# A change to a kernel

A Trainium2 kernel in Tile. Each change is traced through the code before it is run; then its result is given, and at the end why.

## The inputs

From the reference program:

~~~python
D_MODEL = 1024
BATCH = 1
SEQ = 512
DEPTH = 2
CHUNK = 64
D_MIX = D_MODEL
GLA_DV = 96
GLA_DK = 48
GLA_WIDTH = 3 * D_MODEL // 8
GLA_HEADS = GLA_WIDTH // GLA_DV
GLA_KEY_WIDTH = GLA_HEADS * GLA_DK
GLA_GATE_RANK = 16
GLA_GATE_TAU = 16.0
CONV_WIDTH = D_MODEL // 4
CONV_KERNEL = 31
ATT_HEAD_DIM = 64
ATT_WIDTH = 3 * D_MODEL // 8
ATT_HEADS = ATT_WIDTH // ATT_HEAD_DIM
ATT_LEFT_CHUNKS = 8
ATT_BAND_CHUNKS = ATT_LEFT_CHUNKS + 1
ATT_BAND = ATT_BAND_CHUNKS * CHUNK
MAX_REL_DIST = 128
N_REL = 2 * MAX_REL_DIST + 1
D_FF = 4 * D_MODEL
EPS = 1e-6
NEG_INF = -1e30
IN_SIZES = (
    GLA_KEY_WIDTH,
    GLA_KEY_WIDTH,
    GLA_WIDTH,
    GLA_WIDTH,
    GLA_GATE_RANK,
    2 * CONV_WIDTH,
    ATT_WIDTH,
    ATT_WIDTH,
    ATT_WIDTH,
)
D_IN = int(sum(IN_SIZES))
IN_SPLITS = [int(s) for s in np.cumsum(IN_SIZES)[:-1]]
kernel_name = "hybrid_gla_conformer_chunkattn_encoder"
_first_inputs = setup_inputs
_narrow_inputs = setup_inputs
~~~

The reference program's inputs, by name, type and shape:

~~~text
x: float32 [1, 512, 1024]
norm_mix: float32 [2, 1024]
w_in: float32 [2, 1024, 2832]
w_gla_gate: float32 [2, 16, 192]
b_gla_gate: float32 [2, 192]
gla_norm: float32 [2, 384]
w_dw: float32 [2, 31, 256]
b_dw: float32 [2, 256]
conv_ln_g: float32 [2, 256]
conv_ln_b: float32 [2, 256]
rel_bias: float32 [2, 6, 257]
w_out: float32 [2, 1024, 1024]
norm_ffn: float32 [2, 1024]
w_up: float32 [2, 1024, 4096]
w_down: float32 [2, 4096, 1024]
norm_final: float32 [1024]
~~~

## The kernel

This version passes the check below.

~~~python
from contextlib import ExitStack, nullcontext
import concourse.bass as bass
import concourse.tile as tile
from concourse import mybir
from concourse._compat import with_exitstack
F32 = mybir.dt.float32
F32R = mybir.dt.float32r
AF = mybir.ActivationFunctionType
ALU = mybir.AluOpType
AX = mybir.AxisListType
P = 128
DM = 1024
T = 512
NT = T // P
KT = DM // P
DEPTH = 2
CHUNK = 64
NCH = T // CHUNK
GH, GDK, GDV = 4, 48, 96
GP = 64
GTAU = 16.0
CW, CK = 256, 31
AH, AD = 6, 64
FF = 4 * DM
EPS = 1e-6
NEG = -1e30
MAXREL = 128
N_IN, N_UP = 9, 32
OUT_K = ((5, 6, 3, 4), (7, 0, 1, 2))
CHA = 192 + 288
CHB = 96 + 384
CHC = 384
NC3 = 3 * P
PAIRS0 = ((0, "vv"), (2, "pp"), (4, "pp"), (6, "pp"))
PAIRS1 = ((0, "v"), (1, "v"), (2, "pp"), (4, "vv"), (6, "pv"))
GRAIN = 2
SBUFS, BBUFS, RAWBUFS, HIBUFS = 50, 4, 3, 4
SNBUFS, PSBUFS = 5, 4
LAG = 1
PACE = (
    (0, 0, 0.2),
    (0, 0, 0.5),
    (0.4, 0, 0.4),
    (0.2, 0, 0.45),
    (0.42, 0, 0.45),
    (0.5, 0.45, 0.2),
    (0.62, 1.0, 0.4),
    (0.45, 0.65),
)
NWARM = 8
C_NM, C_NF, C_DW, C_BD, C_LG, C_LB, NCOL = 0, 8, 16, 78, 80, 82, 84
K_ID, K_TRI, K_IND, K_QS, NK = 0, 128, 256, 258, 259
@with_exitstack
def encoder_kernel(
    ctx: ExitStack,
    tc: tile.TileContext,
    xT: bass.AP,
    wc: bass.AP,
    wo: bass.AP,
    wm: bass.AP,
    wta: bass.AP,
    wtb: bass.AP,
    wtc: bass.AP,
    cols_d: bass.AP,
    wgate: bass.AP,
    gnorm: bass.AP,
    relx: bass.AP,
    nfin: bass.AP,
    consts: bass.AP,
    out: bass.AP,
):
    nc = tc.nc
    cp = ctx.enter_context(tc.tile_pool(name="cp", bufs=1))
    wp = ctx.enter_context(tc.tile_pool(name="wp", bufs=1))
    sp = ctx.enter_context(tc.tile_pool(name="sp", bufs=1))
    pp = ctx.enter_context(tc.tile_pool(name="pp", bufs=1, space=bass.MemoryType.PSUM))
    def s_tile(name, dt=F32):
        return sp.tile([P, T], dt, tag="s", bufs=SBUFS, name=name)
    def small(shape, name):
        return sp.tile(shape, F32, tag="sm", bufs=24, name=name)
    def mm_ps(name):
        return pp.tile([P, T], F32, tag="mm", bufs=3, name=name)
    def aux_ps(name):
        return pp.tile([P, T], F32, tag="aux", bufs=5, name=name)
    hT = [cp.tile([P, T], F32, name=f"hT{k}") for k in range(KT)]
    kc = cp.tile([P, NK], F32, name="kc")
    ones = cp.tile([P, P], F32, name="ones")
    ones_r = cp.tile([P, P], F32R, name="ones_r")
    tri_r = cp.tile([P, P], F32R, name="tri_r")
    nf = cp.tile([P, KT], F32, name="nf")
    eps = cp.tile([P, 1], F32, name="eps")
    ksp = [cp.tile([P, 2, GH, GP], F32, name=f"ksp{i}") for i in range(2)]
    hp = [cp.tile([P, CK - 1 + T], F32, name=f"hp{i}") for i in range(2)]
    ident = kc[:, K_ID : K_ID + P]
    tri = kc[:, K_TRI : K_TRI + P]
    ind = kc[:, K_IND : K_IND + 2]
    qsc = kc[:, K_QS : K_QS + 1]
    ahead = [False]
    def prep(src, n, name):
        raw = wp.tile([P, n], F32, tag="wraw", bufs=RAWBUFS, name=f"r_{name}")
        hi = wp.tile([P, n], F32R, tag="whi", bufs=HIBUFS, name=f"h_{name}")
        lo = wp.tile([P, n], F32R, tag="wlo", bufs=HIBUFS, name=f"l_{name}")
        with tc.high_priority() if ahead[0] else nullcontext():
            nc.sync.dma_start(out=raw, in_=src)
            nc.scalar.copy(out=hi, in_=raw)
            nc.vector.tensor_tensor(out=lo, in0=raw, in1=hi.bitcast(F32), op=ALU.subtract)
        return hi, lo
    def split(full, name):
        hi = s_tile(f"{name}h", F32R)
        lo = s_tile(f"{name}l", F32R)
        nc.scalar.copy(out=hi, in_=full)
        nc.vector.tensor_tensor(out=lo, in0=full, in1=hi.bitcast(F32), op=ALU.subtract)
        return hi, lo
    def spread(ps, w, full, name):
        hi, lo = split(full, name)
        nc.tensor.matmul(out=ps, lhsT=w, rhs=hi, start=True, stop=False)
        nc.tensor.matmul(out=ps, lhsT=w, rhs=lo, start=False, stop=True)
    def scaled_split(kt, gcol, name):
        hi = s_tile(f"{name}h", F32R)
        lo = s_tile(f"{name}l", F32R)
        nc.scalar.activation(out=hi, in_=hT[kt], func=AF.Copy, scale=gcol)
        nc.vector.scalar_tensor_tensor(
            out=lo, in0=hT[kt], scalar=gcol, in1=hi.bitcast(F32), op0=ALU.mult, op1=ALU.subtract
        )
        return hi, lo
    def add_square(kt, ss, name):
        if kt == 0:
            nc.scalar.activation(out=ss, in_=hT[kt], func=AF.Square)
        else:
            sq = s_tile(f"{name}sq")
            nc.scalar.activation(out=sq, in_=hT[kt], func=AF.Square)
            nc.vector.tensor_tensor(out=ss, in0=ss, in1=sq, op=ALU.add)
    def group(ps, w, x, kts, first, last, m=P, cols=slice(0, T)):
        hi, lo = w
        n = len(kts)
        for i, kt in enumerate(kts):
            xh, xl = (a[:, cols] for a in x[kt])
            sl = slice(i * m, (i + 1) * m)
            nc.tensor.matmul(out=ps, lhsT=hi[:, sl], rhs=xh, start=first and i == 0, stop=False)
            nc.tensor.matmul(out=ps, lhsT=hi[:, sl], rhs=xl, start=False, stop=False)
            nc.tensor.matmul(out=ps, lhsT=lo[:, sl], rhs=xh, start=False, stop=last and i == n - 1)
    def col_sums(src, name, w=ones):
        pc = aux_ps(f"{name}pc")
        for j in range(NT):
            nc.tensor.matmul(
                out=pc[:, j : j + 1], lhsT=src[:, j * P : (j + 1) * P], rhs=w[:, 0:1],
                start=True, stop=True,
            )
        return pc[:, 0:NT]
    def rsqrt(n, name, alloc=None, v=None, ps=None, scale=1.0):
        names = ("y", "t", "r") if ps is None else ("y", "t", "r", "v")
        y, t, r, *rest = (
            (alloc(f"{name}{i}") if alloc else small([P, n], f"{name}{i}"))[:, 0:n] for i in names
        )
        if v is None:
            v = rest[0]
            nc.scalar.activation(out=t, in_=ps, func=AF.Ln, scale=scale, bias=eps)
            nc.vector.tensor_scalar(
                out=v, in0=ps, scalar1=scale, scalar2=EPS, op0=ALU.mult, op1=ALU.add
            )
        else:
            nc.scalar.activation(out=t, in_=v, func=AF.Ln)
        nc.scalar.activation(out=y, in_=t, func=AF.Exp, scale=-0.5)
        nc.vector.scalar_tensor_tensor(out=r, in0=y, scalar=-0.5, in1=y, op0=ALU.mult, op1=ALU.mult)
        nc.vector.tensor_tensor(out=r, in0=r, in1=v, op=ALU.mult)
        nc.vector.scalar_tensor_tensor(out=r, in0=r, scalar=1.5, in1=y, op0=ALU.add, op1=ALU.mult)
        return r
    def bcast(c, name):
        dg = s_tile(f"{name}dg")
        for j in range(NT):
            nc.vector.tensor_scalar(
                out=dg[:, j * P : (j + 1) * P], in0=ident, scalar1=c[:, j : j + 1],
                scalar2=None, op0=ALU.mult,
            )
        pb = aux_ps(f"{name}pb")
        nc.tensor.matmul(out=pb, lhsT=ones, rhs=dg, start=True, stop=True)
        return pb
    def bcast_sb(c, name):
        pb = bcast(c, name)
        rb = s_tile(f"{name}rb")
        nc.scalar.copy(out=rb, in_=pb)
        return rb
    def log_sigmoid(z, n, name):
        t = s_tile(f"{name}t")
        nc.scalar.activation(out=t[:, :n], in_=z, func=AF.Abs)
        nc.scalar.activation(out=t[:, :n], in_=t[:, :n], func=AF.Exp, scale=-1.0)
        nc.scalar.activation(out=t[:, :n], in_=t[:, :n], func=AF.Ln, bias=1.0)
        ls = s_tile(f"{name}ls")
        nc.vector.scalar_tensor_tensor(
            out=ls[:, :n], in0=z, scalar=0.0, in1=t[:, :n], op0=ALU.min, op1=ALU.subtract
        )
        return ls
    def sigmoid(z, n, name):
        ls = log_sigmoid(z, n, name)
        nc.scalar.activation(out=ls[:, :n], in_=ls[:, :n], func=AF.Exp)
        return ls
    class Steps:
        def __init__(self, gen):
            self.gen, self.due = gen, 0.0
        def go(self, n):
            self.due += n
            while self.due >= 1.0:
                self.due -= 1.0
                next(self.gen, None)
        def finish(self):
            for _ in self.gen:
                pass
    def products_us(n):
        return n * T * 3 / 2400.0
    nc.scalar.preload_act_table_set("natural_log_exp_and_others")
    nc.vector.memset(ones, 1.0)
    nc.vector.memset(eps, EPS)
    nc.vector.tensor_copy(out=ones_r, in_=ones)
    warm = aux_ps("warm")
    for i in range(NWARM):
        nc.tensor.matmul(out=warm[:, 0:P], lhsT=ones, rhs=ones, start=i == 0, stop=i == NWARM - 1)
    for i in range(2):
        nc.gpsimd.memset(ksp[i], 0.0)
        nc.gpsimd.memset(hp[i][:, 0 : CK - 1], 0.0)
    halves = (slice(0, T // 2), slice(T // 2, T))
    def final_norm(ss, c):
        n = T // 2
        nm_ = f"nf{c.start}"
        sq = s_tile(f"{nm_}sq")
        nc.scalar.activation(out=sq[:, c], in_=hT[KT - 1][:, c], func=AF.Square)
        pb = aux_ps(f"{nm_}pb")
        nc.tensor.matmul(out=pb[:, 0:n], lhsT=ones, rhs=ss[:, c], start=True, stop=False)
        nc.tensor.matmul(out=pb[:, 0:n], lhsT=ones, rhs=sq[:, c], start=False, stop=True)
        return rsqrt(n, nm_, s_tile, ps=pb[:, 0:n], scale=1.0 / DM)
    def final_scale(r, c, pairs):
        n = T // 2
        nm_ = f"nf{c.start}"
        for m0, engines in pairs:
            k = len(engines)
            o = s_tile(f"{nm_}o{m0}")
            for i in range(k):
                m = m0 + i
                oi = o[:, i * n : (i + 1) * n]
                if engines[i] == "p":
                    hn = s_tile(f"{nm_}h{m}")
                    nc.scalar.activation(
                        out=hn[:, 0:n], in_=hT[m][:, c], func=AF.Copy, scale=nf[:, m : m + 1]
                    )
                    nc.gpsimd.tensor_tensor(out=oi, in0=hn[:, 0:n], in1=r, op=ALU.mult)
                else:
                    nc.vector.scalar_tensor_tensor(
                        out=oi, in0=hT[m][:, c], scalar=nf[:, m : m + 1], in1=r,
                        op0=ALU.mult, op1=ALU.mult,
                    )
            nc.sync.dma_start(
                out=out[m0 : m0 + k, :, c].rearrange("m p t -> p m t"),
                in_=o[:, 0 : k * n].rearrange("p (m t) -> p m t", t=n),
            )
    x = [None] * KT
    ss = None
    rf = []
    for l in range(DEPTH):
        cl = cp.tile([P, NCOL], F32, name=f"cl{l}")
        if l > 0:
            nc.sync.dma_start(out=cl, in_=cols_d[l])
        wg = cp.tile([P, GH * GP], F32, name=f"wg{l}")
        gn = cp.tile([P, GH * GDV], F32, name=f"gn{l}")
        if l == 0:
            ss = s_tile("ss0")
        def w_tile(i):
            return prep(wm[l, i], KT * P, f"w{l}_{i}")
        def in_group(i, alloc=mm_ps):
            w = w_tile(i)
            ps = alloc(f"in{l}_{i}")
            group(ps, w, x, range(KT), True, True)
            return ps
        def in_pieces(i, done, alloc=mm_ps):
            w = w_tile(i)
            ps = alloc(f"in{l}_{i}")
            for k in range(0, KT, GRAIN):
                wk = tuple(a[:, k * P : (k + GRAIN) * P] for a in w)
                group(ps, wk, x, range(k, k + GRAIN), k == 0, k + GRAIN == KT)
                if k + GRAIN < KT:
                    yield products_us(GRAIN)
            done(ps)
            yield products_us(GRAIN)
        psb = [mm_ps(f"cv{l}_{c}") for c in range(3)]
        k = 0
        for n in (1, 1, 2, 2, 2):
            if l == 0:
                for i in range(n):
                    nc.sync.dma_start(out=hT[k + i], in_=xT[k + i])
                if k == 0:
                    nc.sync.dma_start(out=cl, in_=cols_d[l])
            w = prep(wc[l, :, k * NC3 : (k + n) * NC3], n * NC3, f"wc{l}_{k}")
            for i in range(n):
                kt = k + i
                if l == 0:
                    x[kt] = scaled_split(kt, cl[:, C_NM + kt : C_NM + kt + 1], f"x0_{kt}")
                    add_square(kt, ss, f"s0_{kt}")
                for c in range(3):
                    wk = tuple(a[:, i * NC3 + c * P : i * NC3 + (c + 1) * P] for a in w)
                    group(psb[c], wk, x[kt : kt + 1], [0], kt == 0, kt == KT - 1)
            k += n
        if l == 0:
            nc.sync.dma_start(out=kc, in_=consts)
            nc.sync.dma_start(out=nf, in_=nfin)
            nc.vector.tensor_copy(out=tri_r, in_=tri)
        nc.sync.dma_start(out=wg, in_=wgate[l])
        nc.sync.dma_start(out=gn, in_=gnorm[l : l + 1, :].broadcast_to([P, GH * GDV]))
        rc = rsqrt(NT, f"n1_{l}", ps=col_sums(ss, f"n1_{l}"), scale=1.0 / DM)
        psb.append(in_group(0, aux_ps))
        ahead[0] = True
        rb = bcast_sb(rc, f"n1_{l}")
        sg = []
        for c in range(2):
            b_s = s_tile(f"cb{l}_{c}")
            nc.vector.tensor_tensor(out=b_s, in0=psb[c], in1=rb, op=ALU.mult)
            sg.append(sigmoid(b_s, T, f"cs{l}_{c}"))
        for c in range(2):
            psa = psb[2 + c]
            a_s = s_tile(f"ca{l}_{c}")
            nc.vector.tensor_tensor(out=a_s, in0=psa, in1=rb, op=ALU.mult)
            nc.vector.tensor_tensor(out=hp[c][:, CK - 1 :], in0=a_s, in1=sg[c], op=ALU.mult)
        mix = [None] * KT
        def conv_steps():
            acc = [s_tile(f"acc{l}_{c}") for c in range(2)]
            def weight(c, j):
                return cl[:, C_DW + c * CK + j : C_DW + c * CK + j + 1]
            def tap(c, j):
                nc.vector.scalar_tensor_tensor(
                    out=acc[c], in0=hp[c][:, j : j + T], scalar=weight(c, j), in1=acc[c],
                    op0=ALU.mult, op1=ALU.add,
                )
            for c in range(2):
                nc.scalar.activation(
                    out=acc[c], in_=hp[c][:, 0:T], func=AF.Identity, scale=weight(c, 0),
                    bias=cl[:, C_BD + c : C_BD + c + 1],
                )
            for j in range(1, CK):
                for c in range(2):
                    tap(c, j)
                yield True
            sm = s_tile(f"lns{l}")
            nc.vector.tensor_tensor(out=sm, in0=acc[0], in1=acc[1], op=ALU.add)
            pm = aux_ps(f"lnm{l}")
            spread(pm, ones_r, sm, f"lnm{l}")
            yield True
            sq = []
            for c in range(2):
                nc.vector.scalar_tensor_tensor(
                    out=acc[c], in0=pm, scalar=-1.0 / CW, in1=acc[c], op0=ALU.mult, op1=ALU.add
                )
                q = s_tile(f"lnq{l}_{c}")
                nc.scalar.activation(out=q, in_=acc[c], func=AF.Square)
                sq.append(q)
            nc.vector.tensor_tensor(out=sq[0], in0=sq[0], in1=sq[1], op=ALU.add)
            yield True
            pv = aux_ps(f"lnp{l}")
            spread(pv, ones_r, sq[0], f"lnv{l}")
            rr = rsqrt(T, f"ln{l}", s_tile, ps=pv, scale=1.0 / CW)
            yield True
            for c in range(2):
                z = acc[c]
                nc.vector.scalar_tensor_tensor(
                    out=z, in0=z, scalar=cl[:, C_LG + c : C_LG + c + 1], in1=rr,
                    op0=ALU.mult, op1=ALU.mult,
                )
                nc.vector.tensor_scalar(
                    out=z, in0=z, scalar1=cl[:, C_LB + c : C_LB + c + 1], scalar2=None, op0=ALU.add
                )
                s = sigmoid(z, T, f"sw{l}_{c}")
                nc.vector.tensor_tensor(out=s, in0=z, in1=s, op=ALU.mult)
                mix[3 + c] = split(s, f"mc{l}_{c}")
                yield True
        conv = Steps(conv_steps())
        g_s = [s_tile(f"gg{l}_{t}") for t in range(NT)]
        v_s = [s_tile(f"gv{l}_{t}") for t in range(NT)]
        av = [s_tile(f"av{l}_{t}") for t in range(NT)]
        gates = [None] * NT
        qT = [None, None]
        gmx = []
        def gla_query(i, ps):
            q = s_tile(f"gq{l}_{i}")
            if i == 0:
                nc.gpsimd.memset(q[32:64], 1.0)
                parts = (slice(0, GDK), slice(64, P))
            else:
                parts = (slice(0, P),)
            for pr in parts:
                nc.vector.scalar_tensor_tensor(
                    out=q[pr], in0=ps[pr], scalar=qsc[pr], in1=rb[pr], op0=ALU.mult, op1=ALU.mult
                )
            qT[i] = q
        def token_group(wt, n, name, evac):
            ws = [prep(wt[l, i], 2 * n, f"{name}{l}_{i}") for i in range(4)]
            for t in range(NT):
                ps = mm_ps(f"{name}{l}p{t}")
                ts = slice(t * P, (t + 1) * P)
                for kt in range(KT):
                    hi, lo = (a[:, (kt % 2) * n : (kt % 2 + 1) * n] for a in ws[kt // 2])
                    xh, xl = x[kt]
                    nc.tensor.matmul(out=ps[:, :n], lhsT=xh[:, ts], rhs=hi, start=kt == 0, stop=False)
                    nc.tensor.matmul(out=ps[:, :n], lhsT=xh[:, ts], rhs=lo, start=False, stop=False)
                    nc.tensor.matmul(out=ps[:, :n], lhsT=xl[:, ts], rhs=hi, start=False, stop=kt == KT - 1)
                    if kt == KT - 1:
                        evac(t, ps)
                    if (kt + 1) % GRAIN == 0:
                        yield products_us(GRAIN) * n / T
        def scaled(out, in_, t):
            nc.scalar.activation(out=out, in_=in_, func=AF.Copy, scale=rc[:, t : t + 1])
        def evac_a(t, ps):
            scaled(
                ksp[t // 2][:, t % 2, :, 0:GDK], ps[:, 0:192].rearrange("p (h d) -> p h d", d=GDK), t
            )
            scaled(v_s[t][:, 0:288], ps[:, 192:480], t)
        def evac_b(t, ps):
            scaled(v_s[t][:, 288:384], ps[:, 0:96], t)
            scaled(av[t][:, 0:384], ps[:, 96:480], t)
        def evac_c(t, ps):
            scaled(g_s[t][:, 0:384], ps[:, 0:384], t)
            s = sigmoid(g_s[t][:, 0:384], 384, f"gs{l}_{t}")
            nc.gpsimd.tensor_tensor(out=s[:, 0:384], in0=s[:, 0:384], in1=g_s[t][:, 0:384], op=ALU.mult)
            gates[t] = s
        def gla_gates(kd, decs):
            ls = []
            for i in range(2):
                pz = aux_ps(f"gz{l}_{i}")
                for j in range(2):
                    t = 2 * i + j
                    nc.tensor.matmul(
                        out=pz[:, j * 256 : (j + 1) * 256], lhsT=qT[0][:, t * P : (t + 1) * P],
                        rhs=wg, start=True, stop=True,
                    )
                a = log_sigmoid(pz, T, f"gl{l}_{i}")
                px = aux_ps(f"gx{l}_{i}")
                spread(px, tri_r, a, f"gxs{l}_{i}")
                e = s_tile(f"ge{l}_{i}")
                nc.scalar.activation(out=e, in_=px, func=AF.Exp, scale=1.0 / GTAU)
                nc.vector.tensor_tensor(
                    out=e, in0=e, in1=ksp[i].rearrange("p a h d -> p (a h d)"), op=ALU.mult
                )
                kd.append(e)
                ls.append(a)
                yield True
            pe_ = aux_ps(f"gn{l}")
            for t in range(NT):
                if t == 2:
                    yield True
                for pr in range(2):
                    o0 = (t % 2) * 256 + pr * P
                    nc.tensor.matmul(
                        out=pe_[:, pr * NCH + 2 * t : pr * NCH + 2 * t + 2],
                        lhsT=ls[t // 2][:, o0 : o0 + P], rhs=ind, start=True, stop=True,
                    )
            dec = small([P, 2 * NCH], f"dec{l}")
            nc.scalar.activation(out=dec, in_=pe_[:, 0 : 2 * NCH], func=AF.Exp, scale=1.0 / GTAU)
            decs.append(dec)
            yield True
        def gla_states(kd, dec, o_s):
            prev = None
            for t in range(NT):
                sts = []
                for h in range(2):
                    n = 2 * t + h
                    rows = slice(h * CHUNK, (h + 1) * CHUNK)
                    pk = aux_ps(f"kv{l}_{n}")
                    for pr in range(2):
                        for hh in range(2):
                            hd = 2 * pr + hh
                            o0 = (t % 2) * 256 + hd * GP
                            nc.tensor.matmul(
                                out=pk[hh * GP : (hh + 1) * GP, pr * GDV : (pr + 1) * GDV],
                                lhsT=kd[t // 2][rows, o0 : o0 + GP],
                                rhs=v_s[t][rows, hd * GDV : (hd + 1) * GDV], start=True, stop=True,
                            )
                    cur = sp.tile([P, 2 * GDV], F32, tag="st", bufs=4, name=f"st{l}_{n}")
                    if n == 0:
                        nc.vector.tensor_copy(out=cur, in_=pk[:, 0 : 2 * GDV])
                    else:
                        for pr in range(2):
                            cc = slice(pr * GDV, (pr + 1) * GDV)
                            nc.vector.scalar_tensor_tensor(
                                out=cur[:, cc], in0=prev[:, cc],
                                scalar=dec[:, pr * NCH + n : pr * NCH + n + 1], in1=pk[:, cc],
                                op0=ALU.mult, op1=ALU.add,
                            )
                    prev = cur
                    sts.append(cur)
                    yield True
                o = s_tile(f"os{l}_{t}")
                ov = o[:, 0:384].rearrange("p (a b d) -> p a b d", b=2, d=GDV)
                for hh in range(2):
                    rr = slice(hh * GP, (hh + 1) * GP)
                    po = aux_ps(f"go{l}_{t}_{hh}")
                    for pr in range(2):
                        for h in range(2):
                            n = 2 * t + h
                            nc.tensor.matmul(
                                out=po[h * CHUNK : (h + 1) * CHUNK, pr * GDV : (pr + 1) * GDV],
                                lhsT=qT[pr][rr, n * CHUNK : (n + 1) * CHUNK],
                                rhs=sts[h][rr, pr * GDV : (pr + 1) * GDV], start=True, stop=True,
                            )
                    nc.scalar.copy(
                        out=ov[:, :, hh, :],
                        in_=po[:, 0 : 2 * GDV].rearrange("p (a d) -> p a d", d=GDV),
                    )
                o_s.append(o)
                yield True
                sq = s_tile(f"oq{l}_{t}")
                nc.scalar.activation(out=sq[:, 0:384], in_=o[:, 0:384], func=AF.Square)
                vs = small([P, GH], f"ov{l}_{t}")
                nc.vector.reduce_sum(
                    out=vs, in_=sq[:, 0:384].rearrange("p (h d) -> p h d", d=GDV), axis=AX.X
                )
                nc.vector.tensor_scalar(
                    out=vs, in0=vs, scalar1=1.0 / GDV, scalar2=EPS, op0=ALU.mult, op1=ALU.add
                )
                r = rsqrt(GH, f"on{l}_{t}", v=vs)
                for g in range(GH):
                    gc = slice(g * GDV, (g + 1) * GDV)
                    nc.vector.scalar_tensor_tensor(
                        out=o[:, gc], in0=o[:, gc], scalar=r[:, g : g + 1], in1=gn[:, gc],
                        op0=ALU.mult, op1=ALU.mult,
                    )
                yield True
        def gla_out(o_s, t):
            o = o_s[t]
            nc.vector.tensor_tensor(
                out=o[:, 0:384], in0=o[:, 0:384], in1=gates[t][:, 0:384], op=ALU.mult
            )
            pt = aux_ps(f"ot{l}_{t}")
            for f in range(3):
                nc.tensor.transpose(
                    out=pt[:, f * P : (f + 1) * P], in_=o[:, f * P : (f + 1) * P], identity=ident
                )
            ts = slice(t * P, (t + 1) * P)
            if t == 0:
                gmx.extend(
                    tuple(s_tile(f"gm{l}_{f}{i}", F32R) for i in range(2)) for f in range(3)
                )
            for f, (hi, lo) in enumerate(gmx):
                src = pt[:, f * P : (f + 1) * P]
                nc.scalar.copy(out=hi[:, ts], in_=src)
                nc.vector.tensor_tensor(
                    out=lo[:, ts], in0=src, in1=hi.bitcast(F32)[:, ts], op=ALU.subtract
                )
        biases = [[] for _ in range(3)]
        def load_bias(pr):
            for s in range(2):
                h = 2 * pr + s
                b = sp.tile([P, T], F32, tag="bias", bufs=BBUFS, name=f"ab{l}_{h}")
                nc.sync.dma_start(out=b, in_=relx[l, h])
                nc.gpsimd.memset(b[0:CHUNK, T - CHUNK : T], NEG)
                biases[pr].append(b)
        def att_evac(pr, i, ps):
            name = f"{l}_{pr}_{i}"
            s = s_tile(f"aq{name}")
            nc.vector.scalar_tensor_tensor(
                out=s, in0=ps, scalar=AD ** -0.5 if i == 0 else 1.0, in1=rb,
                op0=ALU.mult, op1=ALU.mult,
            )
            qk[pr].append(split(s, f"qk{name}"))
        def att_pair(pr, qk):
            (qh, ql), (kh, kl) = qk
            po = aux_ps(f"ao{l}_{pr}")
            bias = biases[pr]
            probs, pts = {}, {}
            def scores(i):
                nk = max((i + 1) * P, 2 * P)
                qc = slice(i * P, (i + 1) * P)
                pss = [aux_ps(f"sc{l}_{2 * pr + s}_{i}") for s in range(2)]
                for t, (q, k) in enumerate(((qh, kh), (ql, kh), (qh, kl))):
                    for s in range(2):
                        rows = slice(s * AD, (s + 1) * AD)
                        nc.tensor.matmul(
                            out=pss[s][:, 0:nk], lhsT=q[rows, qc], rhs=k[rows, 0:nk],
                            start=t == 0, stop=t == 2,
                        )
                return pss
            def softmax(i, s, psc):
                n = (i + 1) * P
                nm_ = f"{l}_{2 * pr + s}_{i}"
                sn = sp.tile([P, T], F32, tag="sn", bufs=SNBUFS, name=f"sn{nm_}")
                mx = small([P, 1], f"mx{nm_}")
                nc.vector.tensor_tensor_reduce(
                    out=sn[:, 0:n], in0=psc[:, 0:n], in1=bias[s][:, T - n : T], scale=-1.0,
                    scalar=3.0e38, op0=ALU.add, op1=ALU.min, accum_out=mx,
                )
                sm = small([P, 1], f"su{nm_}")
                nc.scalar.activation(
                    out=sn[:, 0:n], in_=sn[:, 0:n], func=AF.Exp, scale=-1.0, bias=mx, accum_out=sm
                )
                ri = small([P, 1], f"ri{nm_}")
                nc.vector.reciprocal(out=ri, in_=sm)
                nc.scalar.activation(out=sn[:, 0:n], in_=sn[:, 0:n], func=AF.Copy, scale=ri)
                probs[i, s] = sn
            def turn(i, s):
                n = (i + 1) * P
                nm_ = f"{l}_{2 * pr + s}_{i}"
                sn = probs[i, s]
                pt = aux_ps(f"pt{nm_}")
                for j in range(i + 1):
                    nc.tensor.transpose(
                        out=pt[:, j * P : (j + 1) * P], in_=sn[:, j * P : (j + 1) * P], identity=ident
                    )
                p_ = sp.tile([P, T], F32, tag="ps", bufs=PSBUFS, name=f"ps{nm_}")
                nc.scalar.copy(out=p_[:, 0:n], in_=pt[:, 0:n])
                pts[i, s] = p_
            def values(i):
                for j in range(i + 1):
                    for s in range(2):
                        h = 2 * pr + s
                        nc.tensor.matmul(
                            out=po[s * AD : (s + 1) * AD, i * P : (i + 1) * P],
                            lhsT=av[j][:, h * AD : (h + 1) * AD],
                            rhs=pts[i, s][:, j * P : (j + 1) * P],
                            start=j == 0, stop=j == i,
                        )
            for idx in range(NT + LAG + 1):
                if idx < NT:
                    pss = scores(idx)
                    for s in range(2):
                        softmax(idx, s, pss[s])
                    yield True
                if 0 <= idx - LAG < NT:
                    for s in range(2):
                        turn(idx - LAG, s)
                    yield True
                if 0 <= idx - LAG - 1 < NT:
                    values(idx - LAG - 1)
                    yield True
            mix[5 + pr] = split(po, f"ma{l}_{pr}")
        qk = [[] for _ in range(3)]
        o_s = []
        def qk_into(pr):
            load_bias(pr)
            for i in range(2):
                yield from in_pieces(
                    3 + 2 * pr + i, lambda ps: att_evac(pr, i, ps), aux_ps if pr == 0 else mm_ps
                )
        def gla_queries():
            for i in range(2):
                yield from in_pieces(1 + i, lambda ps: gla_query(i, ps))
        def att_steps():
            for pr in range(3):
                yield from att_pair(pr, qk[pr])
        def gla_steps():
            kd, decs = [], []
            yield from gla_gates(kd, decs)
            yield from gla_states(kd, decs[0], o_s)
            for t in range(NT):
                gla_out(o_s, t)
                yield True
            for f in range(3):
                mix[f] = gmx[f]
        x2 = [None] * KT
        ss = s_tile(f"ss2_{l}")
        def out_proj(part):
            n = KT // 2
            for m in range(KT):
                if m % 2 == 0:
                    w2 = prep(wo[l, part, m // 2], 2 * n * P, f"wo{l}_{part}_{m}")
                w = tuple(a[:, (m % 2) * n * P : (m % 2 + 1) * n * P] for a in w2)
                ps = mm_ps(f"op{l}_{part}_{m}")
                for i in range(0, n, GRAIN):
                    wk = tuple(a[:, i * P : (i + GRAIN) * P] for a in w)
                    group(ps, wk, mix, OUT_K[part][i : i + GRAIN], i == 0, i + GRAIN == n)
                    if i + GRAIN < n:
                        yield products_us(GRAIN)
                nc.vector.tensor_tensor(out=hT[m], in0=hT[m], in1=ps, op=ALU.add)
                if part == 1:
                    x2[m] = scaled_split(m, cl[:, C_NF + m : C_NF + m + 1], f"x2{l}_{m}")
                    add_square(m, ss, f"s2{l}_{m}")
                yield products_us(GRAIN)
        att, gla = Steps(att_steps()), Steps(gla_steps())
        for units, rates in (
            (qk_into(0), PACE[0]),
            (token_group(wtb, CHB, "tb", evac_b), PACE[1]),
            (qk_into(1), PACE[2]),
            (gla_queries(), PACE[3]),
            (token_group(wta, CHA, "ta", evac_a), PACE[4]),
            (qk_into(2), PACE[5]),
            (token_group(wtc, CHC, "tc", evac_c), PACE[6]),
        ):
            for us in units:
                for s, n in zip((att, gla, conv), rates):
                    s.go(n * us)
        conv.finish()
        for us in out_proj(0):
            for s, n in zip((att, gla), PACE[7]):
                s.go(n * us)
        att.finish()
        gla.finish()
        for r in out_proj(1):
            pass
        r2b = None
        ssn = s_tile(f"ss1_{l + 1}")
        xn = [None] * KT
        last = l == DEPTH - 1
        if not last:
            cln = cp.tile([P, KT], F32, name=f"cln{l}")
            nc.sync.dma_start(out=cln, in_=cols_d[l + 1, :, C_NM : C_NM + KT])
        for half in range(2):
            hh = []
            for i in range(N_UP // 2):
                f = half * (N_UP // 2) + i
                w = w_tile(N_IN + f)
                ps = mm_ps(f"up{l}_{f}")
                group(ps, w, x2, range(KT), True, True)
                if half == 0 and i == 0:
                    pv = aux_ps(f"n2p{l}")
                    spread(pv, ones_r, ss, f"n2s{l}")
                    v, y, r2b = (s_tile(f"n2{i}{l}") for i in ("v", "y", "r"))
                    nc.vector.tensor_scalar(
                        out=v, in0=pv, scalar1=1.0 / DM, scalar2=EPS, op0=ALU.mult, op1=ALU.add
                    )
                    nc.scalar.activation(out=y, in_=pv, func=AF.Ln, scale=1.0 / DM, bias=eps)
                    nc.scalar.activation(out=y, in_=y, func=AF.Exp, scale=-1.0)
                    nc.vector.scalar_tensor_tensor(
                        out=r2b, in0=v, scalar=-1.0, in1=y, op0=ALU.mult, op1=ALU.mult
                    )
                    nc.vector.scalar_tensor_tensor(
                        out=r2b, in0=r2b, scalar=2.0, in1=y, op0=ALU.add, op1=ALU.mult
                    )
                r = s_tile(f"ur{l}_{f}")
                nc.scalar.activation(out=r, in_=ps, func=AF.Relu)
                nc.scalar.activation(out=r, in_=r, func=AF.Square)
                hi = s_tile(f"uh{l}_{f}", F32R)
                lo = s_tile(f"ul{l}_{f}", F32R)
                nc.vector.tensor_copy(out=hi, in_=r)
                nc.vector.tensor_tensor(out=lo, in0=r, in1=hi.bitcast(F32), op=ALU.subtract)
                hh.append((hi, lo))
            for m in range(KT):
                ws = [w_tile(N_IN + N_UP + m * 4 + half * 2 + q) for q in range(2)]
                ends = last and half == 1 and m == KT - 1
                for c in halves if ends else (slice(0, T),):
                    ps = mm_ps(f"dn{l}_{half}_{m}_{c.start}")
                    for q in range(2):
                        group(ps[:, c], ws[q], hh[q * KT : (q + 1) * KT], range(KT), q == 0, q == 1, cols=c)
                    t = s_tile(f"dt{l}_{half}_{m}_{c.start}")
                    nc.vector.tensor_tensor(out=t[:, c], in0=ps[:, c], in1=r2b[:, c], op=ALU.mult)
                    nc.vector.tensor_tensor(out=hT[m][:, c], in0=hT[m][:, c], in1=t[:, c], op=ALU.add)
                    if ends:
                        rf.append((final_norm(ssn, c), c))
                        if c.start == 0:
                            final_scale(*rf[0], PAIRS0)
                if half == 1 and not ends:
                    add_square(m, ssn, f"s1{l + 1}_{m}")
                    if not last:
                        xn[m] = scaled_split(m, cln[:, m : m + 1], f"x{l + 1}_{m}")
        x, ss = xn, ssn
    final_scale(*rf[1], PAIRS1)
def _layout(a):
    import numpy as np
    f = np.float32
    def arr(n):
        return np.asarray(a[n])
    def tall(w):
        return w.reshape(-1, P, w.shape[1]).transpose(1, 0, 2).reshape(P, -1)
    def pad_heads(w):
        o = np.zeros(w.shape[:-1] + (GH, GP), f)
        o[..., :GDK] = w.reshape(w.shape[:-1] + (GH, GDK))
        return o.reshape(w.shape[:-1] + (GH * GP,))
    w_in, w_out, w_up, w_down = arr("w_in"), arr("w_out"), arr("w_up"), arr("w_down")
    gq, gk, gv, gg, glr, cu, aq, ak, av = 0, 192, 384, 768, 1152, 1168, 1680, 2064, 2448
    wm = np.empty((DEPTH, N_IN + 2 * N_UP, P, KT * P), f)
    wo = np.empty((DEPTH, 2, KT // 2, P, KT * P), f)
    wc = np.empty((DEPTH, P, KT * NC3), f)
    wta = np.empty((DEPTH, 4, P, 2 * CHA), f)
    wtb = np.empty((DEPTH, 4, P, 2 * CHB), f)
    wtc = np.empty((DEPTH, 4, P, 2 * CHC), f)
    cols = np.empty((DEPTH, P, NCOL), f)
    wgate = np.zeros((DEPTH, P, GH * GP), f)
    wgl, bgl = arr("w_gla_gate"), arr("b_gla_gate")
    for l in range(DEPTH):
        w = w_in[l]
        qp = pad_heads(w[:, gq : gq + 192])
        qa = qp[:, 0:P].copy()
        qa[:, 112:128] = w[:, glr : glr + 16]
        c3 = np.concatenate([w[:, cu + o : cu + o + P] for o in (256, 384, 0)], axis=1)
        wc[l] = c3.reshape(KT, P, NC3).transpose(1, 0, 2).reshape(P, KT * NC3)
        tiles = [w[:, cu + P : cu + 2 * P], qa, qp[:, P : 2 * P]]
        for p in range(AH // 2):
            tiles += [w[:, aq + p * P : aq + (p + 1) * P], w[:, ak + p * P : ak + (p + 1) * P]]
        w6 = w_out[l].reshape(KT, P, KT // 2, 2, P)
        for part, ks in enumerate(OUT_K):
            wo[l, part] = w6[list(ks)].transpose(2, 1, 3, 0, 4).reshape(KT // 2, P, KT * P)
        tiles += [w_up[l][:, m * P : (m + 1) * P] for m in range(N_UP)]
        tiles += [
            w_down[l][q * DM : (q + 1) * DM, m * P : (m + 1) * P] for m in range(KT) for q in range(4)
        ]
        for i, t in enumerate(tiles):
            wm[l, i] = tall(t)
        def wide(c):
            return c.reshape(4, 2, P, c.shape[1]).transpose(0, 2, 1, 3).reshape(4, P, -1)
        wta[l] = wide(np.concatenate([w[:, gk : gk + 192], w[:, gv : gv + 288]], axis=1))
        wtb[l] = wide(np.concatenate([w[:, gv + 288 : gv + 384], w[:, av : av + 384]], axis=1))
        wtc[l] = wide(w[:, gg : gg + 384])
        cols[l, :, C_NM : C_NM + 8] = arr("norm_mix")[l].reshape(8, P).T
        cols[l, :, C_NF : C_NF + 8] = arr("norm_ffn")[l].reshape(8, P).T
        cols[l, :, C_DW : C_DW + 62] = (
            arr("w_dw")[l].reshape(CK, 2, P).transpose(2, 1, 0).reshape(P, 2 * CK)
        )
        for c, n in ((C_BD, "b_dw"), (C_LG, "conv_ln_g"), (C_LB, "conv_ln_b")):
            cols[l, :, c : c + 2] = arr(n)[l].reshape(2, P).T
        wgate[l, 112:128] = pad_heads(wgl[l])
        wgate[l, GDK] = pad_heads(bgl[l])
    dist = np.arange(P)[:, None] + (T - P) - np.arange(T)[None, :]
    relx = arr("rel_bias")[:, :, np.clip(dist, -MAXREL, MAXREL) + MAXREL]
    i = np.arange(P)
    consts = np.zeros((P, NK), f)
    consts[:, K_ID : K_ID + P] = i[:, None] == i[None, :]
    consts[:, K_TRI : K_TRI + P] = (i[:, None] > i[None, :]) & (
        i[:, None] // CHUNK == i[None, :] // CHUNK
    )
    consts[:, K_IND : K_IND + 2] = i[:, None] // CHUNK == np.arange(2)[None, :]
    consts[:, K_QS] = np.where(i < 112, GDK ** -0.5, 1.0)
    return {
        "xT": np.ascontiguousarray(arr("x")[0].T).reshape(KT, P, T),
        "wc": wc,
        "wo": wo,
        "wm": wm,
        "wta": wta,
        "wtb": wtb,
        "wtc": wtc,
        "cols": cols,
        "wgate": wgate,
        "gnorm": arr("gla_norm"),
        "relx": np.ascontiguousarray(relx),
        "nfin": np.ascontiguousarray(arr("norm_final").reshape(8, P).T),
        "consts": consts,
    }
def kernel(**inputs):
    import numpy as np
    import concourse.bacc as bacc
    from concourse.bass_utils import run_bass_kernel_spmd
    nc = bacc.Bacc("TRN2", target_bir_lowering=False, num_devices=1)
    arrays, args = {}, []
    for name, a in _layout(inputs).items():
        a = np.ascontiguousarray(a)
        arrays[f"in_{name}"] = a
        args.append(
            nc.dram_tensor(f"in_{name}", a.shape, mybir.dt.from_np(a.dtype), kind="ExternalInput").ap()
        )
    o = nc.dram_tensor("out_y", (KT, P, T), F32, kind="ExternalOutput").ap()
    with tile.TileContext(nc) as tc:
        encoder_kernel(tc, *args, o)
    r = run_bass_kernel_spmd(nc, [arrays], core_ids=[0])
    y = np.asarray(r.results[0]["out_y"]).reshape(DM, T)
    return np.ascontiguousarray(y.T)[None]
~~~

## The check

Each version is built for the chip and then run in the instruction-level simulator with its race detector on. The run must end, and the outputs must be finite and agree with the reference within bounds. A version can fail by a data race, a semaphore race, a deadlock, NaN or inf, wrong values, a read of memory that it has not written, or a refusal by the build. The simulator fills memory that was never written with NaN and refuses most reads of bytes that still belong to an earlier tile. Tile gives a tile its slot at its first write; tiles of one tag take their slots in the order in which the code first writes them, while other ready work may be reordered; a deadlock over slots is found when the kernel is built.

## Change 1, to the kernel above

~~~diff
--- before.py
+++ after.py
@@ -34,18 +34,17 @@
 PAIRS0 = ((0, "vv"), (2, "pp"), (4, "pp"), (6, "pp"))
 PAIRS1 = ((0, "v"), (1, "v"), (2, "pp"), (4, "vv"), (6, "pv"))
 GRAIN = 2
-SBUFS, BBUFS, RAWBUFS, HIBUFS = 50, 4, 3, 4
-SNBUFS, PSBUFS = 5, 4
-LAG = 1
+SBUFS, BBUFS, RAWBUFS, HIBUFS = 48, 4, 3, 4
+SNBUFS, PSBUFS = 5, 6
 PACE = (
     (0, 0, 0.2),
     (0, 0, 0.5),
-    (0.4, 0, 0.4),
-    (0.2, 0, 0.45),
-    (0.42, 0, 0.45),
-    (0.5, 0.45, 0.2),
-    (0.62, 1.0, 0.4),
-    (0.45, 0.65),
+    (0.25, 0, 0.4),
+    (0.15, 0, 0.45),
+    (0.3, 0.1, 0.52),
+    (0.35, 0.45, 0.2),
+    (0.38, 0.6, 0.4),
+    (0.3, 0.35),
 )
 NWARM = 8
 C_NM, C_NF, C_DW, C_BD, C_LG, C_LB, NCOL = 0, 8, 16, 78, 80, 82, 84
@@ -453,22 +452,32 @@
             decs.append(dec)
             yield True
         def gla_states(kd, dec, o_s):
+            kvs = []
+            for i in range(2):
+                pk = [aux_ps(f"kv{l}_{i}_{h}") for h in range(2)]
+                for t in (2 * i, 2 * i + 1):
+                    for pr in range(2):
+                        for h in range(2):
+                            rows = slice(h * CHUNK, (h + 1) * CHUNK)
+                            for hh in range(2):
+                                hd = 2 * pr + hh
+                                o0 = (t % 2) * 256 + hd * GP
+                                c0 = (2 * (t % 2) + pr) * GDV
+                                nc.tensor.matmul(
+                                    out=pk[h][hh * GP : (hh + 1) * GP, c0 : c0 + GDV],
+                                    lhsT=kd[i][rows, o0 : o0 + GP],
+                                    rhs=v_s[t][rows, hd * GDV : (hd + 1) * GDV],
+                                    start=True, stop=True,
+                                )
+                kvs.append(pk)
+                yield True
             prev = None
             for t in range(NT):
                 sts = []
                 for h in range(2):
                     n = 2 * t + h
-                    rows = slice(h * CHUNK, (h + 1) * CHUNK)
-                    pk = aux_ps(f"kv{l}_{n}")
-                    for pr in range(2):
-                        for hh in range(2):
-                            hd = 2 * pr + hh
-                            o0 = (t % 2) * 256 + hd * GP
-                            nc.tensor.matmul(
-                                out=pk[hh * GP : (hh + 1) * GP, pr * GDV : (pr + 1) * GDV],
-                                lhsT=kd[t // 2][rows, o0 : o0 + GP],
-                                rhs=v_s[t][rows, hd * GDV : (hd + 1) * GDV], start=True, stop=True,
-                            )
+                    pk = kvs[t // 2][h]
+                    c0 = 2 * (t % 2) * GDV
                     cur = sp.tile([P, 2 * GDV], F32, tag="st", bufs=4, name=f"st{l}_{n}")
                     if n == 0:
                         nc.vector.tensor_copy(out=cur, in_=pk[:, 0 : 2 * GDV])
@@ -477,28 +486,29 @@
                             cc = slice(pr * GDV, (pr + 1) * GDV)
                             nc.vector.scalar_tensor_tensor(
                                 out=cur[:, cc], in0=prev[:, cc],
-                                scalar=dec[:, pr * NCH + n : pr * NCH + n + 1], in1=pk[:, cc],
+                                scalar=dec[:, pr * NCH + n : pr * NCH + n + 1],
+                                in1=pk[:, c0 + pr * GDV : c0 + (pr + 1) * GDV],
                                 op0=ALU.mult, op1=ALU.add,
                             )
                     prev = cur
                     sts.append(cur)
-                    yield True
                 o = s_tile(f"os{l}_{t}")
                 ov = o[:, 0:384].rearrange("p (a b d) -> p a b d", b=2, d=GDV)
-                for hh in range(2):
-                    rr = slice(hh * GP, (hh + 1) * GP)
-                    po = aux_ps(f"go{l}_{t}_{hh}")
-                    for pr in range(2):
+                pos = [aux_ps(f"go{l}_{t}_{hh}") for hh in range(2)]
+                for pr in range(2):
+                    for hh in range(2):
+                        rr = slice(hh * GP, (hh + 1) * GP)
                         for h in range(2):
                             n = 2 * t + h
                             nc.tensor.matmul(
-                                out=po[h * CHUNK : (h + 1) * CHUNK, pr * GDV : (pr + 1) * GDV],
+                                out=pos[hh][h * CHUNK : (h + 1) * CHUNK, pr * GDV : (pr + 1) * GDV],
                                 lhsT=qT[pr][rr, n * CHUNK : (n + 1) * CHUNK],
                                 rhs=sts[h][rr, pr * GDV : (pr + 1) * GDV], start=True, stop=True,
                             )
+                for hh in range(2):
                     nc.scalar.copy(
                         out=ov[:, :, hh, :],
-                        in_=po[:, 0 : 2 * GDV].rearrange("p (a d) -> p a d", d=GDV),
+                        in_=pos[hh][:, 0 : 2 * GDV].rearrange("p (a d) -> p a d", d=GDV),
                     )
                 o_s.append(o)
                 yield True
@@ -561,18 +571,22 @@
             po = aux_ps(f"ao{l}_{pr}")
             bias = biases[pr]
             probs, pts = {}, {}
-            def scores(i):
-                nk = max((i + 1) * P, 2 * P)
-                qc = slice(i * P, (i + 1) * P)
-                pss = [aux_ps(f"sc{l}_{2 * pr + s}_{i}") for s in range(2)]
-                for t, (q, k) in enumerate(((qh, kh), (ql, kh), (qh, kl))):
+            def scores(idx):
+                pss = [aux_ps(f"sc{l}_{2 * pr + s}_{idx[0]}") for s in range(2)]
+                for i in idx:
+                    nk = max((i + 1) * P, 2 * P)
+                    c0 = (i - idx[0]) * nk
+                    qc = slice(i * P, (i + 1) * P)
+                    for t, (q, k) in enumerate(((qh, kh), (ql, kh), (qh, kl))):
+                        for s in range(2):
+                            rows = slice(s * AD, (s + 1) * AD)
+                            nc.tensor.matmul(
+                                out=pss[s][:, c0 : c0 + nk], lhsT=q[rows, qc], rhs=k[rows, 0:nk],
+                                start=t == 0, stop=t == 2,
+                            )
+                for i in idx:
                     for s in range(2):
-                        rows = slice(s * AD, (s + 1) * AD)
-                        nc.tensor.matmul(
-                            out=pss[s][:, 0:nk], lhsT=q[rows, qc], rhs=k[rows, 0:nk],
-                            start=t == 0, stop=t == 2,
-                        )
-                return pss
+                        softmax(i, s, pss[s][:, (i - idx[0]) * 2 * P :])
             def softmax(i, s, psc):
                 n = (i + 1) * P
                 nm_ = f"{l}_{2 * pr + s}_{i}"
@@ -612,19 +626,19 @@
                             rhs=pts[i, s][:, j * P : (j + 1) * P],
                             start=j == 0, stop=j == i,
                         )
-            for idx in range(NT + LAG + 1):
-                if idx < NT:
-                    pss = scores(idx)
+            def turns(*idx):
+                for i in idx:
                     for s in range(2):
-                        softmax(idx, s, pss[s])
-                    yield True
-                if 0 <= idx - LAG < NT:
-                    for s in range(2):
-                        turn(idx - LAG, s)
-                    yield True
-                if 0 <= idx - LAG - 1 < NT:
-                    values(idx - LAG - 1)
-                    yield True
+                        turn(i, s)
+            def attended(*idx):
+                for i in idx:
+                    values(i)
+            for step, *idx in (
+                (scores, (0, 1)), (scores, (2,)), (turns, 0, 1), (scores, (3,)), (turns, 2),
+                (attended, 0, 1), (turns, 3), (attended, 2, 3),
+            ):
+                step(*idx)
+                yield True
             mix[5 + pr] = split(po, f"ma{l}_{pr}")
         qk = [[] for _ in range(3)]
         o_s = []
~~~

### Trace

1. Hunks in order.
   - Constants: `SBUFS` 50 to 48, `PSBUFS` 4 to 6, `LAG` removed, `PACE` rates changed. Tags `s` and `ps`, and the interleaving of the three generators.
   - `gla_states` head: four `kv` tiles (tag `aux`, 5 slots), each [128, 512], written before any state.
   - `gla_states` body: `pk` is taken from `kvs`, columns offset by `c0`; the yield per state is gone; two `go` tiles are written interleaved.
   - `scores`: takes a tuple, packs i = 0 and 1 into one bank per head, and calls `softmax` itself.
   - `att_pair` loop: an explicit eight-step list; tags `sn`, `ps`, `aux`.

2. Space. Tag `s` loses two [128, 512] F32 tiles and tag `ps` gains two of the same size, 2048 bytes per partition each. Net growth is zero.

3. Indices of `kv`. `c0 = (2 * (t % 2) + pr) * GDV` gives 0, 96, 192, 288, so columns 0..383 of a 512-column bank. The reader for t = 1 or 3 uses `c0 = 192` plus `pr * 96`, which matches. For n = 0, `pk[:, 0 : 2 * GDV]` is t = 0, pr = 0 and 1. Each product is a single matmul with `start=True, stop=True`, so a later start that clears the bits of the bank harms nothing: the Trainium skill's PSUM page says only bits are cleared, not data. Row tiles h = 0 and h = 1 write separate tiles `pk[0]` and `pk[1]`, hence separate banks. The indices close.

4. `go` tiles. Does one bank see two row tiles? `pos[hh]` is written only from rows `rr` of the same hh, both for `qT` and `sts`, so the row tile is constant per bank. Closed by `rr = slice(hh * GP, (hh + 1) * GP)`.

5. `scores((0, 1))`. nk is 256 for i = 0 and for i = 1, so c0 is 0 and 256, filling 512 columns. Each i finishes its three-product group before the next i opens in that bank: t = 2 is the stop, then i = 1 begins. `softmax` reads `[:, (i - idx[0]) * 2 * P :]`, offset 256 for i = 1, and uses n = 256 columns from it. For `(2,)` nk is 384 and for `(3,)` 512, offset 0. `softmax` is defined after `scores` but before its first call. Closed.

6. `sn` slots. Softmax 0 and 1 take four tiles; softmax 2 takes the fifth, and its second head needs a sixth. Does this lock? The slot comes from `turn(0, 0)`, later in the code, which needs an `aux` slot and a `ps` slot but nothing from that softmax. In pair 0 no gla step runs. In pair 1 the gap holds gla steps 2 and 3 (`gz`, `gx`, part of `gn`); in pair 2 it holds steps 14 and 15. None holds `kv` tiles that wait on a blocked small tile, so `turn(0, 0)` can be scheduled. No cycle.

7. `aux` slots. Four `kv` plus `go..0_0` make five, and `go..0_1` needs one more. It comes when n = 2 has read `kvs[0][0]`. State n = 2 needs only state 1, `dec` and a `st` slot (four, holding n = 0..3), so it is ready work and may go ahead. Afterwards two `kv`, one `ao` and two `go` fit five. No forced cycle.

8. `ps` slots. turns 0, 1 and 2 make six tiles before `attended(0, 1)`; six slots exist. turns 3 takes those freed by `values(0)` and later. Closed by `PSBUFS = 6`.

9. `PACE` and names. Cumulative attention steps: 2.56 after `qk_into(1)`, 4.10 after queries, 9.86 after `ta`, 13.44 after `qk_into(2)`, 19.28 after `tc`. Pair 1 starts at step 9 and pair 2 at step 17, after their `qk` lists are full. `mix[6]` is set at step 17, before `out_proj(0)` reads it. Gla step 1 comes in the ninth `ta` unit, after `ksp[0]` is filled at unit 8; step 2 comes after `ta`. `gla_out(0)` is step 15, in the fifteenth `tc` unit, after `gates[0]`. Closed.

10. `s` slots in the mixer. Does 48 suffice? At `qk_into(2)` unit 4 the live tiles are about: x 16, rb 1, v 4, av 4, qT 2, kd 2, ls 2, acc 2, qk[1] 4, qk[2] 2 plus one temporary, mix[5] 2, conv temporaries 3, which is 45. In `tc` the `v_s` and `kd` tiles are already free. No overflow shows here.

11. `s` slots in the FFN, code that the diff leaves alone but whose tag it shrinks. `x2[m] = scaled_split(...)` makes 8 pairs, 16 tiles, all of tag `s`. They are read by `group(ps, w, x2, range(KT), True, True)` in both halves, so they remain live throughout half 0. `hh.append((hi, lo))` runs for 16 values of i, giving 32 tiles. `r2b` is one more, written at half 0, i = 0, and read by every down product. The temporary `r` is one more.
   - First trip: x2 16, the norm tiles of `n2` (v and y go free), r2b 1, r 1, hi, lo. Fits.
   - Middle, i = 7: 16 + 1 + 14 held, + 3 = 34. Fits.
   - Last, i = 15: 16 + 1 + 30 = 47 held; `r` takes slot 48; `hi` needs slot 49.
   With `lo` as well the need is 50, exactly the old `SBUFS`.

12. Can anything free a slot at that point? `r` is freed only after `lo` is computed from `hi`. The 30 `hh` tiles are each read by all eight down columns m; every down group with q = 1 reads `hh[15]`, whose `hi` is unwritten. At most three `mm` tiles can be open, so m = 7 cannot finish its reads. The `x2` tiles are freed only after the last up product of half 1; those products fill `mm` tiles whose evacuation goes to later tiles `ur` of tag `s`, which are first written after `uh..15`. `r2b` waits for the downs. Even if `r` vanished, 16 + 32 + 1 = 49 exceeds 48. Reordering other ready work opens no exit, and the generators of the mixer have already finished.

13. Weighing. The bank packing, the column offsets and the order of steps hold. The `sn` and `aux` shortages resolve through ready later work. The `s` tag in the first FFN half of layer 0 needs 50 tiles at once against 48, with every holder waiting on the tile that gets no slot. This is certain on every schedule. The forecast is a slot deadlock, found when the kernel is built.

Verdict before the run: it deadlocks (chance of passing: 3 in 100).

### Result

The version deadlocked.

~~~text
DeadlockException: Deadlock detected!
Tile ab1_4_5621 (needed by I-5622, InstDMACopy from kernel.py::558) is waiting for a slot of tag 'bias' of pool 'sp' (bufs=4); all of that tag's slots are held by ab1_0_4836, ab1_1_4839, ab1_2_5074, ab1_3_5077.
Tile uh0_15_2943 (needed by I-2945, InstTensorCopy from kernel.py::740) is waiting for a slot of tag 's' of pool 'sp' (bufs=48); all of that tag's slots are held by n2r0_2364, uh0_0_2373, uh0_10_2753, uh0_11_2791, uh0_12_2829, uh0_13_2867, uh0_14_2905, uh0_1_2411, uh0_2_2449, uh0_3_2487, uh0_4_2525, uh0_5_2563, uh0_6_2601, uh0_7_2639, uh0_8_2677, uh0_9_2715, ul0_0_2374, ul0_10_2754, ul0_11_2792, ul0_12_2830, ul0_13_2868, ul0_14_2906, ul0_1_2412, ul0_2_2450, ul0_3_2488, ul0_4_2526, ul0_5_2564, ul0_6_2602, ul0_7_2640, ul0_8_2678, ul0_9_2716, ur0_15_2940, x20_0h_2151, x20_0l_2152, x20_1h_2170, x2 [cut]
Tile h_w0_54_3146 (needed by I-3149, InstTensorCopy from kernel.py::104) is waiting for a slot of tag 'whi' of pool 'wp' (bufs=4); all of that tag's slots are held by h_w0_42_2954, h_w0_46_3018, h_w0_50_3082, h_w0_53_3140.
Tile r_w0_61_3267 (needed by I-3270, InstDMACopy from kernel.py::103) is waiting for a slot of tag 'wraw' of pool 'wp' (bufs=3); all of that tag's slots are held by r_w0_54_3145, r_w0_57_3203, r_w0_58_3209.
Tile dn0_0_3_0_3151 (needed by I-3152, InstMatmult from kernel.py::138) is waiting for a slot of tag 'mm' of pool 'pp' (bufs=3); all of that tag's slots are held by dn0_0_0_0_2959, dn0_0_1_0_3023, dn0_0_2_0_3087.
If the tiles on a line above must be live at the same time, raise bufs= for their tag or give some of them another tag.
  line 856, in kernel: with tile.TileContext(nc) as tc:
~~~

## Trying a fix

Steps 11 and 12 found it: `uh0_15` lacks a slot of `s`; the visible part of its cut holder list shows `ur0_15`, `n2r0`, earlier halves and `x2`, and `SBUFS` 48 set it off. Moving `r2b`, `ur` and `dt` to idle `ps` slots needs no space.

~~~diff
--- before.py
+++ after.py
@@ -76,4 +76,6 @@
     def s_tile(name, dt=F32):
         return sp.tile([P, T], dt, tag="s", bufs=SBUFS, name=name)
+    def ps_tile(name):
+        return sp.tile([P, T], F32, tag="ps", bufs=PSBUFS, name=name)
     def small(shape, name):
         return sp.tile(shape, F32, tag="sm", bufs=24, name=name)
@@ -721,5 +723,6 @@
                     pv = aux_ps(f"n2p{l}")
                     spread(pv, ones_r, ss, f"n2s{l}")
-                    v, y, r2b = (s_tile(f"n2{i}{l}") for i in ("v", "y", "r"))
+                    v, y = (s_tile(f"n2{i}{l}") for i in ("v", "y"))
+                    r2b = ps_tile(f"n2r{l}")
                     nc.vector.tensor_scalar(
                         out=v, in0=pv, scalar1=1.0 / DM, scalar2=EPS, op0=ALU.mult, op1=ALU.add
@@ -733,5 +736,5 @@
                         out=r2b, in0=r2b, scalar=2.0, in1=y, op0=ALU.add, op1=ALU.mult
                     )
-                r = s_tile(f"ur{l}_{f}")
+                r = ps_tile(f"ur{l}_{f}")
                 nc.scalar.activation(out=r, in_=ps, func=AF.Relu)
                 nc.scalar.activation(out=r, in_=r, func=AF.Square)
@@ -748,5 +751,5 @@
                     for q in range(2):
                         group(ps[:, c], ws[q], hh[q * KT : (q + 1) * KT], range(KT), q == 0, q == 1, cols=c)
-                    t = s_tile(f"dt{l}_{half}_{m}_{c.start}")
+                    t = ps_tile(f"dt{l}_{half}_{m}_{c.start}")
                     nc.vector.tensor_tensor(out=t[:, c], in0=ps[:, c], in1=r2b[:, c], op=ALU.mult)
                     nc.vector.tensor_tensor(out=hT[m][:, c], in0=hT[m][:, c], in1=t[:, c], op=ALU.add)
~~~

At the last up product, `x2` and `hh` need 16 + 32 = 48 slots, exactly `SBUFS`; the downs add none because `dt` left the tag. `r2b` holds one of six `ps` slots, and `ur` and `dt` rotate through five after attention ends. Both tags keep their size. In half 1, down 6 also reaches 48. The exact fit and a hidden `aux` wait in layer 1 remain risks, but a pass is likely. Chance of passing: 86 in 100.

The patched version passed the check.

The run bears out the slot count: the FFN of both layers fits 48 slots of `s`. No run tested the three moves alone, and the patched version was not run on a chip. The patch cures the fault and keeps the change whole; it gives up slack, since `ur` and `dt` share five `ps` slots beside `r2b`. "the downs add none" holds in half 0 only: half 1's downs write `ssn`, `sq` and, in layer 0, `xn` tiles of tag `s`. No other place needs mending.

## Why change 1 failed

The rule that decides the case is that a tile waits for a slot of its tag until a holder is released. It comes from the message; the counts come from the code. Before the change `SBUFS` = 50 covered these FFN lines exactly, with no slot to spare, so any smaller number leaves the last trip short. The `whi`, `wraw`, `mm` and `bias` lines of the message are likely consequences.

On a chip. The build stops while the instructions are being ordered, so no program exists and nothing reaches a chip.

The trace in hindsight. The forecast before the first run was right, and steps 11 and 12 decided it.
One step is false. Step 6 says "In pair 0 no gla step runs". Gla step 1 runs in the ninth `ta` unit (9 × 0.12 = 1.08), when attention stands at 4.096 + 9 × 0.36 = 7.336, so at step 7 of pair 0's eight; step 9 itself places that gla step there. The gap between `(scores, (2,))` and `(turns, 0, 1)` in pair 0 is still free of gla steps, so the conclusion survives.
The `sn`, `aux` and `ps` doubts stopped neither layer: the patched version passed with the change's mixer as it stands.

To carry over. When a change lowers `bufs` of a shared tag, count the live tiles at every user of the tag, including code outside the diff: here the held `x2` and `hh` tiles plus `r2b` and the last trip's temporaries needed exactly the old 50.
